# A change to a kernel

A Trainium2 kernel in Tile. Each change is traced through the code before it is run; then its result is given, and at the end why.

## The inputs

From the reference program:

~~~python
D_MODEL = 2048
BATCH = 1
SEQ = 128
DEPTH = 1
DEC_BATCH = 1
DEC_SEQ = 512
PAST_LEN = 128
GRID_W = 64
MLA_HEADS = 8
QK_NOPE = 128
QK_ROPE = 64
V_HEAD = 128
Q_LORA = 512
KV_LORA = 256
MLA_WIDTH = MLA_HEADS * V_HEAD
ROPE_AXIS_FREQS = QK_ROPE // 4
ROPE_THETA = 10000.0
Q_BLOCK = 128
RWKV_HEADS = 16
RWKV_HEAD = 64
RWKV_WIDTH = RWKV_HEADS * RWKV_HEAD
DECAY_LORA = 64
ICLR_LORA = 64
GATE_LORA = 128
MIX_WIDTH = MLA_WIDTH + RWKV_WIDTH
OFF_KV = Q_LORA
OFF_KR = OFF_KV + KV_LORA
OFF_RW = OFF_KR + QK_ROPE
RW_COLS = 3 * RWKV_WIDTH + DECAY_LORA + ICLR_LORA + GATE_LORA
IN_COLS = OFF_RW + RW_COLS
D_FF = ((8 * D_MODEL + 3 * 256 - 1) // (3 * 256)) * 256
LN_EPS = 1e-5
RMS_EPS = 1e-6
GN_EPS = 64e-5
ALPHA = (2.0 * DEPTH) ** 0.25
BETA = (8.0 * DEPTH) ** -0.25
kernel_name = "hymba_mla_rwkv7_flow_step"
F32 = jnp.float32
~~~

The reference program's inputs, by name, type and shape:

~~~text
x_prompt: float32 [1, 128, 2048]
x_sample: float32 [1, 512, 2048]
cache_ckv: float32 [1, 1, 128, 256]
cache_krope: float32 [1, 1, 128, 64]
state_wkv_fwd: float32 [1, 1, 16, 64, 64]
state_wkv_bwd: float32 [1, 1, 16, 64, 64]
c: float32 [1, 2048]
c_ctx: float32 [2048]
w_mod: float32 [1, 2048, 12288]
b_mod: float32 [1, 12288]
w_in: float32 [1, 2048, 4160]
q_norm_g: float32 [1, 512]
kv_norm_g: float32 [1, 256]
w_uq: float32 [1, 512, 1536]
w_uk: float32 [1, 256, 1024]
w_uv: float32 [1, 256, 1024]
tok_shift_mu: float32 [1, 3328]
w0_fwd: float32 [1, 1024]
w_up_fwd: float32 [1, 64, 1024]
a0_fwd: float32 [1, 1024]
a_up_fwd: float32 [1, 64, 1024]
w0_bwd: float32 [1, 1024]
w_up_bwd: float32 [1, 64, 1024]
a0_bwd: float32 [1, 1024]
a_up_bwd: float32 [1, 64, 1024]
g_up: float32 [1, 128, 1024]
k_k: float32 [1, 1024]
k_a: float32 [1, 1024]
r_k: float32 [1, 1024]
gn_g: float32 [1, 1024]
gn_b: float32 [1, 1024]
w_out: float32 [1, 2048, 2048]
ln1_g: float32 [1, 2048]
ln1_b: float32 [1, 2048]
w_ffn_gate: float32 [1, 2048, 5632]
w_ffn_up: float32 [1, 2048, 5632]
w_ffn_down: float32 [1, 5632, 2048]
ln2_g: float32 [1, 2048]
ln2_b: float32 [1, 2048]
~~~

## The kernel

This version passes the check below. Parts that the changes do not touch are left out, as marked.

~~~python
import math
from contextlib import ExitStack
import concourse.bass as bass
import concourse.tile as tile
from concourse import mybir
from concourse._compat import with_exitstack
F32 = mybir.dt.float32
F32R = mybir.dt.float32r
AF = mybir.ActivationFunctionType
ALU = mybir.AluOpType
AX = mybir.AxisListType
PSUM = bass.MemoryType.PSUM
P = 128
NS = 512
NP = 128
NT = NS + NP
HN = NT // 2
NK = NT + NP
HK = NK // 2
D = 2048
KT = D // P
FF = 5632
NFF = FF // P
NPAIR = 8
C = 64
NCH = NT // C
NWIN = 33
ALPHA = 2.0 ** 0.25
LN_EPS = 1e-5
RMS_EPS = 1e-6
GN_EPS = 64e-5
EXPH = math.exp(-0.5)
VEC = {}
_off = 0
for _n, _w in (("bmod", 192), ("qg", 4), ("kvg", 2), ("mu", 26), ("w0", 16), ("a0", 16), ("kk", 8), ("ka", 8),
               ("rk", 8), ("gng", 8), ("gnb", 8), ("ln1g", 16), ("ln1b", 16), ("ln2g", 16), ("ln2b", 16)):
    VEC[_n] = (_off, _w)
    _off += _w
NV = _off
CST = {}
_off = 0
for _n, _w in (("ident", 128), ("gmask", 128), ("lmask", 32), ("par", 2), ("blk", 128), ("cen", 128), ("blk2", 2), ("sel", 2),
               ("ones", 1), ("rot", 128), ("rst", 320)):
    CST[_n] = (_off, _w)
    _off += _w
NC_ = _off
N_S = 12
N_E = 3
N_W = 6
HSC = 1.2
N_RAW = 4
N_WS = 2
N_PART = 6
W_HOP = 1.6
M_HOP = 5.0
N_A = 20
N_K = 9
N_F = 63
N_Q = 4
N_R = 10
NORM1 = "TG"
NORM2 = "GTGV"
class Tensor:
    def __init__(self, eng):
        self.eng, self.now = eng, 0.0
    def matmul(self, out, lhsT, rhs, start, stop):
        n = 1
        for s in rhs.shape[1:]:
            n *= s
        k, m = lhsT.shape[0], lhsT.shape[-1]
        if rhs.dtype == F32R and n >= 256:
            t = n
        else:
            t = 4 * max(n, 16) * (0.25 if m <= 32 and n > 64 else 0.7 if m <= 32 else 0.8 if m <= 64 else 1.0)
        self.now += t / 2400.0
        self.eng.matmul(out, lhsT, rhs, start=start, stop=stop)
    def transpose(self, out, x, ident):
        self.now += 0.11
        self.eng.transpose(out, x, ident)
class Job:
    def __init__(self, gen, rank):
        self.gen, self.rank, self.ready, self.done, self.result = gen, rank, 0.0, False, None
class Jobs:
    def __init__(self, pe):
        self.pe, self.live = pe, []
    def spawn(self, gen, rank):
        job = Job(gen, rank)
        job.ready = self.pe.now
        self.live.append(job)
        return job
    def step(self):
        free = [j for j in self.live if not isinstance(j.ready, Job) or j.ready.done]
        for j in free:
            if isinstance(j.ready, Job):
                j.ready = self.pe.now
        now = max(self.pe.now, min(j.ready for j in free))
        job = min((j for j in free if j.ready <= now), key=lambda j: j.rank)
        self.pe.now = now
        try:
            w = next(job.gen)
            job.ready = w if isinstance(w, Job) else self.pe.now + w
        except StopIteration as e:
            job.done, job.result = True, e.value
            self.live.remove(job)
    def run(self, until=None):
        while self.live and not (until and until.done):
            self.step()
@with_exitstack
def step_kernel(ctx: ExitStack, tc: tile.TileContext, a: dict, o: dict, upto: int = 99, npairs: int = NPAIR, dbg=None):
    nc = tc.nc
    V, A, G, DMA = nc.vector, nc.scalar, nc.gpsimd, nc.sync
    T = Tensor(nc.tensor)
    cp = ctx.enter_context(tc.tile_pool(name="cp", bufs=1))
    sctx = ExitStack()
    sp = sctx.enter_context(tc.tile_pool(name="sp", bufs=1))
    acc_ps = sctx.enter_context(tc.tile_pool(name="accps", bufs=2, space=PSUM))
    m_ps = sctx.enter_context(tc.tile_pool(name="mps", bufs=3, space=PSUM))
    dram = ctx.enter_context(tc.tile_pool(name="dram", bufs=1, space=bass.MemoryType.DRAM))
    uid = [0]
    def nm(s):
        uid[0] += 1
        return f"{s}_{uid[0]}"
    def tile_(name, n, tag, bufs, dtype=F32):
        return sp.tile([P, n], dtype, tag=tag, name=nm(name), bufs=bufs)
    rctx = ExitStack()
    rp = rctx.enter_context(tc.tile_pool(name="rp", bufs=1))
    def rtile(name, n, tag, bufs, dtype=F32):
        return rp.tile([P, n], dtype, tag=tag, name=nm(name), bufs=bufs)
    def slot(name, dtype=F32):
        return rtile(name, NT, "s", N_S, dtype)
    def edge(name):
        return tile_(name, 644, "e", N_E)
    def half(name):
        return rtile(name, HN, "h", 1)
    def half5(name):
        return rtile(name, 512, "h5", 4)
    def small(name, n=16):
        return tile_(name, n, "sm", 16)
    def acc():
        return acc_ps.tile([P, 2, 512], F32, tag="acc", name=nm("acc"))
    def mps():
        return m_ps.tile([P, 512], F32, tag="m", name=nm("m"))
    def xps():
        return m_ps.tile([P, 512], F32, tag="x", name=nm("x"), bufs=1)
    vec = cp.tile([P, NV], F32, name="vec")
    DMA.dma_start(out=vec, in_=a["vecs"])
    cst = sp.tile([P, NC_], F32, name="cst")
    DMA.dma_start(out=cst, in_=a["consts"])
    def vcol(name, i=0, n=1):
        return vec[:, VEC[name][0] + i: VEC[name][0] + i + n]
    def con(name):
        return cst[:, CST[name][0]: CST[name][0] + CST[name][1]]
    ident = con("ident")
    mhalf = cp.tile([P, 16], F32, name="mhalf")
    G.memset(mhalf, -0.5)
    def tt(eng, out, x, y, op):
        eng.tensor_tensor(out=out, in0=x, in1=y, op=op)
    def ts(eng, out, x, s1, s2=None, op0=ALU.mult, op1=ALU.add):
        if s2 is None:
            eng.tensor_scalar(out=out, in0=x, scalar1=s1, scalar2=None, op0=op0)
        else:
            eng.tensor_scalar(out=out, in0=x, scalar1=s1, scalar2=s2, op0=op0, op1=op1)
    def stt(out, x, s, y, op0, op1):
        V.scalar_tensor_tensor(out=out, in0=x, scalar=s, in1=y, op0=op0, op1=op1)
    def act(out, x, f, bias=0.0, scale=1.0):
        A.activation(out, x, f, bias=bias, scale=scale)
    def derived(name, src, n, s1, s2):
        t = cp.tile([P, n], F32, name=name)
        ts(V, t, src, s1, s2)
        return t
    mu_h = derived("mu_h", vcol("mu", 0, 26), 26, 0.5, 0.0)
    mu_c = derived("mu_c", vcol("mu", 0, 26), 26, -1.0, 1.0)
    w0_h = derived("w0_h", vcol("w0", 0, 16), 16, 0.5, 0.0)
    a0_h = derived("a0_h", vcol("a0", 0, 16), 16, 0.5, 0.0)
    ka_h = derived("ka_h", vcol("ka", 0, 8), 8, 0.5, 0.0)
    ka_c = derived("ka_c", vcol("ka", 0, 8), 8, -0.5, 1.0)
    def load_raw(src):
        raw = tile_("raw", 512, "raw", N_RAW)[:, :src.shape[-1]]
        DMA.dma_start(out=raw, in_=src)
        return raw
    def split_w(r):
        n = r.shape[-1]
        hi = tile_("whi", 512, "whi", N_WS, F32R)[:, :n]
        lo = tile_("wlo", 512, "wlo", N_WS, F32R)[:, :n]
        A.copy(hi, r)
        tt(V, lo, r, hi.bitcast(F32), ALU.subtract)
        return hi, lo
    def split_x(x, mk, n=NT):
        hi, lo = mk("xh", F32R), mk("xl", F32R)
        A.copy(hi[:, :n], x)
        tt(V, lo[:, :n], x, hi[:, :n].bitcast(F32), ALU.subtract)
        return hi, lo
    def mm3(ps, w, cols, x, first, last):
        (wh, wl), (xh, xl) = w, x
        for i, (ww, xx) in enumerate(((wh, xh), (wh, xl), (wl, xh))):
            for h in range(2):
                T.matmul(ps[:, h, :HN], ww[:, cols: cols + P], xx[:, h * HN: h * HN + HN],
                         start=first and i == 0, stop=last and i == 2)
            yield 0.0
    def granule(ps, w, g, xs):
        for k in range(4):
            kt = g * 4 + k
            yield from mm3(ps, w, k * P, xs[kt], kt == 0, kt == len(xs) - 1)
    class Weights:
        def __init__(self, srcs):
            self.srcs = iter(srcs)
            self.raw, self.ahead = None, None
            self.get()
            self.get()
        def get(self):
            w, self.ahead = self.ahead, None if self.raw is None else split_w(self.raw)
            src = next(self.srcs, None)
            self.raw = None if src is None else load_raw(src)
            return w
    def big(ps, ws, xs):
        for g in range(len(xs) // 4):
            yield from granule(ps, ws.get(), g, xs)
    def tiles(srcs, n, g0=0):
        return (src[g0 + g] for src in srcs for g in range(n))
    def run(gen):
        for _ in gen:
            pass
    def pv(ps):
        return ps[:, :, :HN]
    def sv(s):
        return s[:, :NT].rearrange("p (h n) -> p h n", h=2)
    mod = cp.tile([P, 96, 2], F32, name="mod")
    def wmod_pairs(n):
        for k in range(0, KT, 2):
            raw = rtile("wm", 2 * NT, "w", N_W)[:, :1024].rearrange("p (k c) -> p k c", k=2)
            DMA.dma_start(out=raw, in_=a["w_mod"][n, k: k + 2].rearrange("k p c -> p k c"))
            yield raw[:, 0]
            yield raw[:, 1]
    def wmod_ahead(n):
        raw = [load_raw(a["w_mod"][n, kt]) for kt in range(2)]
        for kt in range(KT):
            yield raw.pop(0)
            if kt + 2 < KT:
                raw.append(load_raw(a["w_mod"][n, kt + 2]))
    def wmod_chunk(n, raws=wmod_ahead):
        ps = xps()
        for kt, raw in enumerate(raws(n)):
# ... lines 243 to 261 left out
    def mcol(kind, kt, cond):
        return mod[:, kind * 16 + kt, cond: cond + 1]
    def modulate(x, h, mk, ks, kc, kt):
        ts(V, h[:, :NS], x[:, :NS], mcol(kc, kt, 0), mcol(ks, kt, 0))
        ts(V, h[:, NS:NT], x[:, NS:NT], mcol(kc, kt, 1), mcol(ks, kt, 1))
        return split_x(h[:, :NT], mk)
    hctx = ExitStack()
    hp = hctx.enter_context(tc.tile_pool(name="hp", bufs=1))
    ct = hp.tile([P, KT, 2], F32, name="ct")
    DMA.dma_start(out=ct, in_=a["cT"])
    cs = hp.tile([P, KT, 32], F32, name="cs")
    G.memset(cs, 0.0)
    ctt = hp.tile([P, KT, 2], F32, name="ctt")
# ... lines 275 to 277 left out
    def hslot(name, dtype=F32):
        return hp.tile([P, NT], dtype, tag="hs", name=nm(name), bufs=32)
    rkv_d = [[dram.tile([P, NT], F32, name=f"rkv{i}{j}") for j in range(3)] for i in range(npairs)]
    att_d = [dram.tile([P, NT], F32, name=f"att{j}") for j in range(7)]
    mix_d = [dram.tile([P, NT], F32, name=f"mix{j}") for j in range(16)]
    x2_d = [dram.tile([P, NT], F32, name=f"xx{j}") for j in range(16)]
    def long(name):
        return rtile(name, 2 * NT, "w", N_W)
# ... lines 286 to 299 left out
    xw, xa, xl = (rp.tile([P, NT], F32R, name=n) for n in ("xw", "xa", "xl"))
    sg_d = dram.tile([P, NT], F32, name="sg_d")
# ... lines 302 to 304 left out
    order = ExitStack()
    order.enter_context(tc.manual_schedule(engines={mybir.EngineType.PE}))
    def first_mods():
        for n in range(4):
            yield from wmod_chunk(n, wmod_pairs)
            yield from wmod_chunk(4 + n, wmod_pairs)
            for kt in range(4 * n, 4 * n + 4):
                x, h = slot("x"), edge("h")
                DMA.dma_start(out=x, in_=a["xT"][kt])
                h1.append(modulate(x, h, hslot, 0, 1, kt))
    done = {"pair": 0}
    def shifted(f, p0, p1, mk=edge):
        i, j = divmod(f - 2, 3)
        for cols, t in token_shift(p0, p1, f, mk):
            DMA.dma_start(out=rkv_d[i][j][:, cols], in_=t)
        done["pair"] = (f - 1) // 3
    def low_rank():
        for cols, t in token_shift(ps0[:, 0, :HN], ps0[:, 1, :HN], 0):
            act(t[0:64], t[0:64], AF.Tanh)
            t2 = long("tx")[:, cols]
            DMA.dma_start(out=t2[64:128], in_=t[0:64])
            DMA.dma_start(out=t2[0:64], in_=t[64:128])
            A.copy(xw[0:64, cols], t[0:64])
            A.copy(xw[64:128, cols], t2[64:128])
            A.copy(xa[0:64, cols], t2[0:64])
            A.copy(xa[64:128, cols], t[64:128])
            tt(V, xl[0:64, cols], t[0:64], xw[0:64, cols].bitcast(F32), ALU.subtract)
            tt(V, xl[64:128, cols], t[64:128], xa[64:128, cols].bitcast(F32), ALU.subtract)
    def gate_input():
        for cols, t in token_shift(ps1[:, 0, :HN], ps1[:, 1, :HN], 1):
            act(t, t, AF.Tanh, scale=0.5)
            ts(V, t, t, 0.5, 0.5)
            DMA.dma_start(out=sg_d[:, cols], in_=t)
# ... lines 338 to 383 left out
    def rows(h):
        return slice(64 * h, 64 * h + 64)
    def ch(t):
        return t.rearrange("p (c t) -> p c t", t=C)
    def cc(e):
        return slice(e * C, e * C + C)
    def hrow(h):
        return rows(1 - h)
    def wide(name):
        return rtile(name, 2 * NT, "w", N_W).rearrange("p (c b t) -> p c b t", b=2, t=C)
    def h10(t):
        return t.rearrange("p (c t) -> p c t", t=32)
    nd_bufs = [rp.tile([P, 512], F32, name=f"nd{i}") for i in range(1)]
    u_bufs = [rp.tile([P, NT], F32, name=f"uf{i}") for i in range(1)]
# ... lines 398 to 407 left out
        tb = rtile("it", 272, "it", 1)
# ... lines 409 to 442 left out
        def d32(lhs, rhs):
            ps = mps()
            for e, b in blocks:
                pr = slice(32 * b, 32 * b + 32)
                T.matmul(ps[pr, 32 * e: 32 * e + 32], lhs(pr, e, b), rhs[pr, e, :], start=True, stop=True)
            return h10(ps[:, :HN])
# ... lines 449 to 478 left out
    SPL = ((0, 384), (384, 256))
    def stat_cols(sq, rhs, n, bank=mps):
        ps = bank()
        for c in range(5):
            T.matmul(ps[:, c * n: c * n + n], sq[:, c * P: c * P + P], rhs, start=True, stop=True)
        return ps
    def spread(st, n, ps2=None):
        outs = []
        w_ = P // n
        for q, (c0, w) in enumerate(SPL):
            ps = mps() if ps2 is None else ps2[:, q, :]
            for j in range(w // P):
                c = c0 // P + j
                for e in range(n):
                    lhs = st[:, c * n + e: c * n + e + 1].broadcast_to([P, w_])
                    T.matmul(ps[w_ * e: w_ * e + w_, j * P: j * P + P], lhs, ident, start=True, stop=True)
            outs.append(ps)
        return outs
    def rpow(src, n, eps, scale, floor=False):
        st = small("st")
        if floor:
            ts(V, st[:, :n], src, eps, None, ALU.max)
        else:
            ts(V, st[:, :n], src, scale, eps)
        rt = small("rt")
        tt(G, rt[:, :n], st[:, :n], mhalf[:, :n], ALU.pow)
        return rt
    def nat(d, j):
        h = j if d == 0 else 1 - j
        return slice(h * HN, h * HN + HN)
    def view(t, d, j):
        v = t[:, nat(d, j)]
        return v if d == 0 else v[:, ::-1]
    def rwkv_load(i):
        sh = {"carry": rtile("cy", 2 * C, "cy", 1)}
        raw = load_raw(a["lora"][i])
# ... lines 515 to 533 left out
    HV = [slice(0, HN), slice(HN, NT)]
# ... lines 535 to 569 left out
    def rwkv_prep(i, j, sh, u):
        r, kk = sh["r"], sh["kk"]
        ld, ta, dd, nb = (u.pop(n) for n in ("ld", "ta", "dd", "nb"))
        nk = u["nk"] = wide("nk")
        pr = u["pr"] = [wide("pr") for _ in range(2)]
        dd5 = ch(dd)
        for h in range(2):
            rh = rows(h)
            stt(nk[rh, :, h, :], ch(nb)[rh], -0.5, ch(ld)[rh], ALU.mult, ALU.mult)
            tt(V, nk[rh, :, 1 - h, :], ch(ta)[rh], ch(ld)[rh], ALU.mult)
            for d in range(2):
                es = slice(5 * d, 5 * d + 5)
                kv_, rv_ = (ch(t[rh, nat(d, j)]) for t in (kk, r))
                if d == 1:
                    kv_, rv_ = kv_[:, ::-1, ::-1], rv_[:, ::-1, ::-1]
                tt(V, pr[h][rh, es, 0, 1:C], kv_[:, :, 1:C], dd5[rh, es, 0:C - 1], ALU.mult)
                A.copy(pr[h][rh, es, 0, 0:1], kv_[:, :, 0:1])
                tt(G, pr[h][rh, es, 1, :], rv_, dd5[rh, es, :], ALU.mult)
        vr = u["vr"] = half("vr")
        A.copy(vr, view(sh["v"], 1, j))
        yield HOP["vr"]
    def rwkv_grams(i, j, sh, u):
        nk, pr, v = u["nk"], u["pr"], sh["v"]
        sv_, zv, bk = u["sv"], u["zv"], u["bk"] = wide("sv"), wide("zv"), wide("bk")
        for d in range(2):
            src = v[:, nat(0, j)] if d == 0 else u["vr"]
            es = slice(5 * d, 5 * d + 5)
            ps = mps()
            for c in range(5):
                for h in range(2):
                    T.matmul(ps[hrow(h), cc(c)], src[rows(h), cc(c)], ident[rows(h), rows(h)], start=True, stop=True)
            for h in range(2):
                A.copy(sv_[hrow(h), es, h, :], ch(ps[hrow(h), :HN]))
                V.tensor_copy(zv[hrow(h), es, h, :], ch(ps[hrow(h), :HN]))
            yield 0.0
        yield HOP["nk"]
        for e0, n in EG:
            ps = mps()
            for e in range(n):
                T.transpose(ps[:, e * P: e * P + P], nk[:, e0 + e].rearrange("p b t -> p (b t)"), ident)
            A.copy(bk[:, e0: e0 + n].rearrange("p c b t -> p (c b t)"), ps[:, :n * P])
            yield 0.0
        yield HOP["pr"]
        mab, mrb = u["mab"], u["mrb"] = ch(slot("mab")), ch(slot("mrb"))
        for e0, n in EG:
            es = slice(e0, e0 + n)
            for h in range(2):
                ps = mps()
                for e in range(n):
                    T.matmul(ps[:, e * P: e * P + P], nk[rows(h), e0 + e].rearrange("p b t -> p (b t)"),
                             pr[h][rows(h), e0 + e].rearrange("p b t -> p (b t)"), start=True, stop=True)
                ps4 = ps[:, :n * P].rearrange("p (c b t) -> p c b t", b=2, t=C)
                q = 1 - h
                A.copy(mab[rows(h), es], ps4[rows(h), :, 0, :])
                tt(V, pr[h][rows(q), es].rearrange("p c b t -> p c (b t)"),
                   ps4[rows(q)].rearrange("p c b t -> p c (b t)"),
                   con("gmask")[rows(q)].unsqueeze(1).broadcast_to([C, n, P]), ALU.mult)
                tt(V, mrb[rows(h), es], ps4[rows(h), :, 1, :],
                   con("gmask")[rows(h), C:].unsqueeze(1).broadcast_to([C, n, C]), ALU.mult)
                yield HOP["gram"]
    EG = ((0, 4), (4, 4), (8, 2))
    AFTER = {(0, 0): ("next", "next", "next", "next", "carry"), (0, 1): ("next", "final", "next", "next", "carry"),
             (1, 0): ("next", "next", None, "next", "final"), (1, 1): ("next", "next", "next", "next", None)}
    def rwkv_chain(i, j, sh, u):
        sv_, zv, bk, mrb, pr, dc, cy = u["sv"], u["zv"], u["bk"], u["mrb"], u["pr"], u["dc"], sh["carry"]
        def lanes(t, h, e):
            return t[rows(h), e: e + 6: 5, h, :]
        def lane2(t, h):
            return t[rows(h), :2 * C].rearrange("p (d v) -> p d v", v=C)
        if j == 0:
            sh["fs"] = rtile("fs", 2 * C, "fs", 2)
            sh["y"] = slot("y")
        for h in range(2):
            if j == 0:
                for d, e in ((0, 0), (1, 7)):
                    DMA.dma_start(out=sv_[rows(h), e, h, :], in_=a["states"][d, i, rows(h)])
                G.memset(sv_[rows(h), 5, h, :], 0.0)
            else:
                G.tensor_copy(lanes(sv_, h, 0), lane2(cy, h))
                G.memset(sv_[rows(h), 3, h, :], 0.0)
        for e in range(5):
            px = mps()
            for d in range(2):
                for h in range(2):
                    T.matmul(px[rows(h), cc(d)], pr[h][:, 5 * d + e, 0, :], sv_[:, 5 * d + e, h, :], start=True, stop=True)
            xs = rtile("xs", 2 * C, "xs", 2)
            A.copy(xs, px[:, :2 * C])
            yield HOP["x"]
            psg = mps()
            for d in range(2):
                for h in range(2):
                    T.matmul(psg[rows(h), cc(d)], u["u"][rows(h), cc(5 * d + e)], xs[rows(h), cc(d)], start=True, stop=True)
            A.copy(lanes(zv, 0, e), lane2(psg, 0))
            V.tensor_copy(lanes(zv, 1, e), lane2(psg, 1))
            yield HOP["s"]
            to = [AFTER[j, d][e] for d in range(2)]
            ds = [d for d in range(2) if to[d]]
            pn = mps()
            for d in ds:
                for h in range(2):
                    T.matmul(pn[rows(h), cc(d)], bk[:, 5 * d + e, h, :], zv[:, 5 * d + e, h, :], start=True, stop=True)
            sd = rtile("sd", 2 * C, "xs", 2)
            n = len(ds)
            for h in range(2):
                rh = rows(h)
                es = slice(5 * ds[0] + e, 5 * ds[-1] + e + 1, 5)
                dv = slice(ds[0] * C, ds[-1] * C + C)
                s2 = sd[rh, dv].rearrange("p (d v) -> p d v", v=C)
                tt(V, s2, pn[rh, dv].rearrange("p (d v) -> p d v", v=C), sv_[rh, es, h, :], ALU.add)
                dcb = dc[rh, es].unsqueeze(2).broadcast_to([C, n, C])
                if len(set(to[d] for d in ds)) == 1:
                    dst = lanes(sv_, h, e + 1) if to[ds[0]] == "next" and n == 2 else \
                        sv_[rh, 5 * ds[0] + e + 1: 5 * ds[0] + e + 2, h, :] if to[ds[0]] == "next" else \
                        (cy if to[ds[0]] == "carry" else sh["fs"])[rh, dv].rearrange("p (d v) -> p d v", v=C)
                    tt(V, dst, s2, dcb, ALU.mult)
                else:
                    for q, d in enumerate(ds):
                        dst = sv_[rh, 5 * d + e + 1, h, :] if to[d] == "next" else sh["fs"][rh, cc(d)]
                        tt(V, dst, s2[:, q], dcb[:, q], ALU.mult)
            yield HOP["p"] if e < 4 else 0.0
        if j == 1:
            DMA.dma_start(out=o["states"][i], in_=sh["fs"])
        y = sh["y"]
        for d in range(2):
            ps = mps()
            for c in range(5):
                e = 5 * d + c
                oc, ms = (c, slice(0, C)) if d == 0 else (4 - c, slice(None, None, -1))
                for h in range(2):
                    T.matmul(ps[rows(h), cc(oc)], sv_[:, e, h, :], pr[h][:, e, 1, :][:, ms], start=True, stop=False)
                for h in range(2):
                    T.matmul(ps[rows(h), cc(oc)], zv[rows(h), e, h, :], mrb[rows(h), e, :][:, ms], start=False, stop=True)
            if j == 0:
                A.copy(y[:, nat(d, j)], ps[:, :HN])
            else:
                tt(V, y[:, nat(d, j)], ps[:, :HN], y[:, nat(d, j)], ALU.add)
            yield 0.0
    def rwkv_bonus(i, sh):
        r, v, ks = (sh[n] for n in ("r", "v", "ks"))
        stt(ks, ks, vcol("rk", i), r, ALU.mult, ALU.mult)
        yield HOP["p"]
        for hs in HV:
            ps = mps()
            T.matmul(ps[:, :HN], con("blk"), ks[:, hs], start=True, stop=True)
            tt(V, ks[:, hs], ps[:, :HN], v[:, hs], ALU.mult)
            yield HOP["bank"]
    def rwkv_post(i, sh):
        ks, y = sh["ks"], sh["y"]
        gw = rtile("gw", P, "gw", 1)
        DMA.dma_start(out=gw, in_=a["g_up"][i])
        ysq, sg = slot("ysq"), slot("sg")
        DMA.dma_start(out=sg, in_=sg_d)
        for hs in HV:
            ps = mps()
            T.matmul(ps[:, :HN], con("cen"), y[:, hs], start=True, stop=True)
            act(ysq[:, hs], ps[:, :HN], AF.Square)
            V.tensor_copy(y[:, hs], ps[:, :HN])
            yield HOP["bank"]
        yield HOP["x"]
        ss = stat_cols(ysq, con("blk2"), 2)
        rn = rpow(ss[:, :10], 10, GN_EPS, 1.0 / 64)
        yield HOP["pow"]
        for (c0, w), ps in zip(SPL, spread(rn, 2)):
            tt(V, y[:, c0: c0 + w], y[:, c0: c0 + w], ps[:, :w], ALU.mult)
        act(y, y, AF.Identity, bias=vcol("gnb", i), scale=vcol("gng", i))
        tt(G, y, y, ks, ALU.add)
        for hs in HV:
            ps = mps()
            T.matmul(ps[:, :HN], gw, sg[:, hs], start=True, stop=True)
            tt(V, y[:, hs], y[:, hs], ps[:, :HN], ALU.mult)
            yield HOP["bank"]
        DMA.dma_start(out=mix_d[8 + i], in_=y)
    def rwkv():
        def start(i):
            while done["pair"] <= i:
                yield 1.0
            sh = yield from rwkv_load(i)
            u = yield from rwkv_decays(i, 0, sh)
            return sh, u
        def beside_first(i, sh, last):
            if last:
                yield from rwkv_post(*last)
            return sh, (yield from rwkv_decays(i, 1, sh))
        def beside_second(i, sh):
            yield from rwkv_bonus(i, sh)
            if i + 1 < npairs:
                return (yield from start(i + 1))
        sh, u = yield from start(0)
        last = None
        for i in range(npairs):
            for j in range(2):
                yield from rwkv_prep(i, j, sh, u)
                yield from rwkv_grams(i, j, sh, u)
                side = jobs.spawn(beside_second(i, sh) if j else beside_first(i, sh, last), 1)
                u["u"] = yield from inverse(u["mab"])
                yield from rwkv_chain(i, j, sh, u)
                last = (i, sh)
                yield side
                if side.result:
                    sh, u = side.result
        yield from rwkv_post(*last)
    def wmods(first):
        yield first
        for n in range(8, 24):
            yield from wmod_chunk(n)
    HOP = {"load": 4.0, "pow": 3.2, "bank": 0.3, "vr": 1.0, "nk": 2.0, "pr": 2.0, "gram": 0.3, "inv": 12.0, "d32": 1.0,
           "d32b": 1.6, "d64": 1.2, "x": 0.4, "s": 0.5, "p": 0.9}
    HOP = {k: v * HSC for k, v in HOP.items()}
    mods = jobs.spawn(first_mods(), 2)
    if upto >= 2:
        jobs.spawn(rwkv(), 0)
    mg = jobs.spawn(main(), 4)
    if upto >= 3:
        wm = jobs.spawn(wmods(mods), 2)
    jobs.run(mg)
    if upto >= 3:
        jobs.run(wm)
    hctx.close()
    if upto < 3:
        jobs.run()
        order.close()
        if dbg and "rw" in dbg:
            t = edge("dbg")
            DMA.dma_start(out=t[:, :NT], in_=mix_d[8])
            DMA.dma_start(out=dbg["rw"], in_=t[:, :NT])
        rctx.close()
        return
    SCALE = 1.0 / math.sqrt(192.0)
    actx = ExitStack()
    wctx = ExitStack()
    ap_ = actx.enter_context(tc.tile_pool(name="ap", bufs=1, reuse_waits="tile"))
    def aslot(name, dtype=F32):
        return ap_.tile([P, NT], dtype, tag="as", name=nm(name), bufs=N_A)
    def kslot(name, dtype=F32):
        return ap_.tile([P, NK], dtype, tag="ak", name=nm(name), bufs=N_K)
    def rms(j0, n, gname, width, mk):
        raw = []
        ssum = aslot("ssum")
        for j in range(n):
            t = mk("araw")
            DMA.dma_start(out=t[:, :NT], in_=att_d[j0 + j])
            raw.append(t)
            if j == 0:
                act(ssum, t[:, :NT], AF.Square)
            else:
                q = aslot("q2")
                act(q, t[:, :NT], AF.Square)
                tt(G, ssum, ssum, q, ALU.add)
        yield 5.0
        ss = stat_cols(ssum, con("ones"), 1, xps)
        rn = rpow(ss[:, :5], 5, RMS_EPS, 1.0 / width)
        yield 3.2
        pss = spread(rn, 1, acc())
        for j in range(n):
            for (c0, w), ps in zip(SPL, pss):
                stt(raw[j][:, c0: c0 + w], raw[j][:, c0: c0 + w], vcol(gname, j), ps[:, :w], ALU.mult, ALU.mult)
        return raw
    def attention():
        qn = [split_x(t, aslot) for t in (yield from rms(0, 4, "qg", 512, aslot))]
        ckv = yield from rms(4, 2, "kvg", 256, kslot)
        cks = []
        for j in range(2):
            c = ckv[j]
            A.copy(c[:, NT:NK], c[:, NS:NT])
            DMA.dma_start(out=o["ckv"][j], in_=c[:, NT:NK])
            DMA.dma_start(out=c[:, NS:NT], in_=a["ckv_c"][:, j, :])
            hi, lo = kslot("ch", F32R), kslot("cl", F32R)
            A.copy(hi, c)
            tt(V, lo, c, hi.bitcast(F32), ALU.subtract)
            cks.append((hi, lo))
        del ckv, c
        cosn, sinn = edge("cos"), edge("sin")
        DMA.dma_start(out=cosn[:, :NS], in_=a["rope"][0])
        DMA.dma_start(out=sinn[:, :NS], in_=a["rope"][1])
        def rope(x):
            ps = mps()
            T.matmul(ps, con("rot"), x[:, :NS], start=True, stop=True)
            t = aslot("rp")
            tt(V, t[:, :NS], ps, sinn[:, :NS], ALU.mult)
            tt(G, x[:, :NS], x[:, :NS], cosn[:, :NS], ALU.mult)
            tt(V, x[:, :NS], x[:, :NS], t[:, :NS], ALU.add)
        krs = kslot("krs")
        DMA.dma_start(out=krs[:, :NS], in_=att_d[6][:, :NS])
        DMA.dma_start(out=krs[:, NS:NT], in_=a["kr_c"])
        DMA.dma_start(out=krs[:, NT:NK], in_=att_d[6][:, NS:NT])
        DMA.dma_start(out=o["krope"], in_=krs[0:64, NT:NK])
        yield 6.0
        rope(krs)
        yield 0.0
        aw = Weights([x for i in range(4) for x in (a["w_uq"][8 + i], a["w_uv"][i], a["w_uq"][2 * i], a["w_uk"][2 * i],
                                                    a["w_uq"][2 * i + 1], a["w_uk"][2 * i + 1])])
        def uq():
            ps = acc()
            w = aw.get()
            for k in range(4):
                yield from mm3(ps, w, k * P, qn[k], k == 0, k == 3)
            q = aslot("q")
            act(sv(q), pv(ps), AF.Copy, scale=SCALE)
            return q
        def keys():
            wh, wl = aw.get()
            ps = acc()
            for k in range(2):
                xh, xl_ = cks[k]
                for i, (w, x) in enumerate(((wh, xh), (wh, xl_), (wl, xh))):
                    for h in range(2):
                        T.matmul(ps[:, h, :HK], w[:, k * P: k * P + P], x[:, h * HK: h * HK + HK], start=k + i == 0, stop=k * i == 2)
                    yield 0.0
            kT = kslot("kT")
            A.copy(kT.rearrange("p (h n) -> p h n", h=2), ps[:, :, :HK])
            return kT
        def values_of_pair():
            wh, wl = aw.get()
            vs = [kslot("vS"), kslot("vS")]
            for c0, n in ((0, 4), (4, 2)):
                ps = acc()
                for c in range(n):
                    i = 0
                    for k in range(2):
                        ws_ = slice(256 * k, 256 * k + 256)
                        ks_ = slice((c0 + c) * P, (c0 + c) * P + P)
                        for x, w in ((cks[k][0], wh), (cks[k][1], wh), (cks[k][0], wl)):
                            T.matmul(ps[:, c // 2, 256 * (c % 2): 256 * (c % 2) + 256], x[:, ks_], w[:, ws_], start=i == 0, stop=i == 5)
                            i += 1
                    yield 0.0
                for h in range(2):
                    (V.tensor_copy if h else A.copy)(
                        vs[h][:, c0 * P: (c0 + n) * P].rearrange("p (q c d) -> p q c d", q=n // 2, c=2),
                        ps[:, :n // 2, :].rearrange("p q (c h d) -> p q c h d", c=2, h=2)[:, :, :, h, :])
            return vs
        def softmax(ps, p):
            sm = small("smx")
            V.tensor_reduce(out=sm[:, 0:1], in_=ps, op=ALU.max, axis=AX.XY, negate=True)
            A.activation(p, ps, AF.Exp, bias=sm[:, 0:1], scale=1.0, accum_out=sm[:, 1:2])
            V.reciprocal(sm[:, 2:3], sm[:, 1:2])
            return sm[:, 2:3]
        heads = {}
        def prepare(hd):
            if hd % 2 == 0:
                qr = yield from uq()
                vs = yield from values_of_pair()
                rope(qr)
            else:
                qr, vs = (heads[hd - 1][n] for n in ("qr", "vs"))
            q = yield from uq()
            kT = yield from keys()
            heads[hd] = dict(q=q, qr=qr, kT=kT, vs=vs, vS=vs[hd % 2], out=aslot("att"))
        def scores(hd, qb):
            hh, rr = heads[hd], rows(hd % 2)
            qs = slice(qb * P, qb * P + P)
            ps = acc()
            for hf in range(2):
                hs = slice(hf * HN, hf * HN + HN)
                T.matmul(ps[:, hf, :HN], hh["q"][:, qs], hh["kT"][:, hs], start=True, stop=False)
                T.matmul(ps[:, hf, :HN], hh["qr"][rr, qs], krs[rr, hs], start=False, stop=True)
                yield 0.0
            p = aslot("P")
            rc = softmax(pv(ps), sv(p))
            ts(G, p, p, rc, 0.0)
            return p
        def prompt_scores(hd):
            hh, rr = heads[hd], rows(hd % 2)
            ps = mps()
            T.matmul(ps[:, :P], hh["q"][:, NS:NT], hh["kT"][:, NT:NK], start=True, stop=False)
            T.matmul(ps[:, :P], hh["qr"][rr, NS:NT], krs[rr, NT:NK], start=False, stop=True)
            p = hh["pp"] = ap_.tile([P, 2 * P], F32, tag="pp", name=nm("pp"), bufs=1)
            rc = softmax(ps[:, :P].unsqueeze(1), p[:, :P].unsqueeze(1))
            ts(G, p[:, :P], p[:, :P], rc, 0.0)
        def prompt_turn(hd):
            p = heads[hd]["pp"]
            ps = mps()
            T.transpose(ps[:, :P], p[:, :P], ident)
            A.copy(p[:, P:2 * P], ps[:, :P])
        def prompt_values(hd):
            hh = heads[hd]
            ps = mps()
            T.matmul(ps[:, :P], hh["vS"][:, NT:NK], hh["pp"][:, P:2 * P], start=True, stop=True)
            A.copy(hh["out"][:, NS:NT], ps[:, :P])
        def turned(p):
            pt = aslot("PT")
            pp = acc()
            for h_, (c0, w) in enumerate(SPL):
                for c in range(w // P):
                    T.transpose(pp[:, h_, c * P: c * P + P], p[:, c0 + c * P: c0 + c * P + P], ident)
            for h_, (c0, w) in enumerate(SPL):
                (V.tensor_copy if h_ else A.copy)(pt[:, c0: c0 + w], pp[:, h_, :w])
            return pt
        def values(hd, qb, pt):
            hh = heads[hd]
            qs = slice(qb * P, qb * P + P)
            if qb == 0:
                hh["po"] = xps()
            for c in range(5):
                T.matmul(hh["po"][:, qs], hh["vS"][:, c * P: c * P + P], pt[:, c * P: c * P + P], start=c == 0, stop=c == 4)
            if qb == 3:
                A.copy(hh["out"][:, :NS], hh["po"])
                DMA.dma_start(out=mix_d[hd], in_=hh["out"])
        yield from prepare(0)
        ps_ = [(yield from scores(0, 0)), (yield from scores(0, 1))]
        for n in range(32):
            hd, qb = divmod(n, 4)
            if n + 2 >= 32:
                yield 3.0
            pt = turned(ps_.pop(0))
            yield 0.0
            if qb == 1 and hd < 7:
                yield from prepare(hd + 1)
            if n + 2 < 32:
                ps_.append((yield from scores(*divmod(n + 2, 4))))
            if qb < 3:
                (prompt_scores, prompt_turn, prompt_values)[qb](hd)
            if n + 2 >= 32:
                yield 1.5
            values(hd, qb, pt)
            yield 0.0
    def gated(ps, f, kind, res, out):
        g = [mcol(kind, f, cnd) for cnd in range(2)]
        stt(out[:, 0:320], ps[:, 0, :320], g[0], res[:, 0:320], ALU.mult, ALU.add)
        stt(out[:, 320:512], ps[:, 1, :192], g[0], res[:, 320:512], ALU.mult, ALU.add)
        stt(out[:, 512:640], ps[:, 1, 192:320], g[1], res[:, 512:640], ALU.mult, ALU.add)
    def wout_half():
        wp = wctx.enter_context(tc.tile_pool(name="wp", bufs=1, reuse_waits="tile"))
        def wslot(name, dtype=F32, tag="ws", bufs=16):
            return wp.tile([P, NT], dtype, tag=tag, name=nm(name), bufs=bufs)
        ms = []
        for j in range(8):
            t = wslot("mx", F32, "wx", 4)
            DMA.dma_start(out=t, in_=mix_d[j])
            ms.append(split_x(t, wslot))
        ws = Weights(tiles([a["w_out"][f] for f in range(KT)], 2))
        yield 3.0
        for f in range(KT):
            x = wslot("xr", F32, "wx", 4)
            DMA.dma_start(out=x, in_=a["xT"][f])
            ps = acc()
            yield from big(ps, ws, ms)
            gated(ps, f, 2, x, x)
            DMA.dma_start(out=x2_d[f], in_=x)
    def second():
        yield from attention()
        actx.close()
        yield from wout_half()
    jobs.spawn(second(), 3)
    jobs.run()
    order.close()
    wctx.close()
    rctx.close()
    if dbg and "mix" in dbg:
        for j in range(16):
            t = edge("dbg")
            DMA.dma_start(out=t[:, :NT], in_=mix_d[j])
            DMA.dma_start(out=dbg["mix"][j], in_=t[:, :NT])
    sctx.close()
    if upto < 4:
        return
    fp = ctx.enter_context(tc.tile_pool(name="fp", bufs=1, reuse_waits="tile"))
    b_ps = ctx.enter_context(tc.tile_pool(name="bps", bufs=8, space=PSUM))
    def ftile(name, n, tag, bufs, dtype=F32):
        return fp.tile([P, n], dtype, tag=tag, name=nm(name), bufs=bufs)
    def fslot(name, dtype=F32):
        return ftile(name, NT, "fs", N_F, dtype)
    def tmp(name, dtype=F32):
        return ftile(name, HN, "ev", 8, dtype)
    def bank():
        return b_ps.tile([P, 512], F32, tag="b", name=nm("b"))
    idn = fp.tile([P, P], F32, name="idn")
    DMA.dma_start(out=idn, in_=a["consts"][:, CST["ident"][0]: CST["ident"][0] + P])
    one = fp.tile([P, P], F32, name="one")
    G.memset(one, 1.0)
    H1, H2 = slice(0, HN), slice(HN, NT)
    def split_to(x, hi, lo):
        A.copy(hi, x)
        tt(V, lo, x, hi.bitcast(F32), ALU.subtract)
    def operands(n, first, eng=V):
        out = [None] * n
        def second(b1, b2):
            p1, h2_, l2_ = fslot("p1", F32R), fslot("p2", F32R), fslot("p2", F32R)
            split_to(b1[:, H1], p1[:, H1], p1[:, H2])
            tt(G, b1[:, H1], b1[:, H2], b1[:, H1], ALU.subtract)
            split_to(b2, h2_, l2_)
            tt(G, b1[:, H2], b2[:, H2], b1[:, H2], ALU.subtract)
            return b1, b2, p1, h2_, l2_
        def third(b1, b2, p1, h2_, l2_):
            ht, lt, hu, lu = fslot("t1", F32R), fslot("t1", F32R), fslot("t2", F32R), fslot("t2", F32R)
            split_to(b1, ht, lt)
            tt(eng, b2[:, H2], b2[:, H2], b1[:, H1], ALU.subtract)
            tt(eng, b2[:, H1], b2[:, H1], b2[:, H2], ALU.subtract)
            split_to(b2, hu, lu)
            return {1: (p1[:, H1], p1[:, H2]), 2: (h2_[:, H1], l2_[:, H1]), 3: (h2_[:, H2], l2_[:, H2]),
                    5: (ht[:, H1], lt[:, H1]), 7: (ht[:, H2], lt[:, H2]), 6: (hu[:, H2], lu[:, H2]), 4: (hu[:, H1], lu[:, H1])}
        for t in range(n + 2):
            if t < n:
                out[t] = first(t)
            if 0 <= t - 1 < n:
                out[t - 1] = second(*out[t - 1])
            if 0 <= t - 2 < n:
                out[t - 2] = third(*out[t - 2])
        return out
    ORDER = (1, 6, 7, 5, 2, 4, 3)
    class Quads:
        def __init__(self, gen):
            self.gen = gen(self)
            self.buf = []
            for _ in range(N_Q - 1):
                self.push()
        def push(self):
            u = next(self.gen, None)
            if u is not None:
                self.buf.append(u)
        def get(self):
            self.push()
            return self.buf.pop(0)
        def load(self, src):
            w = src.shape[-1]
            raw = ftile("raw", 512, "raw", N_R)[:, :w]
            DMA.dma_start(out=raw, in_=src)
            return raw
        def split(self, r):
            w = r.shape[-1]
            hi, lo = ftile("qh", 512, "qh", N_Q, F32R)[:, :w], ftile("ql", 512, "ql", N_Q, F32R)[:, :w]
            split_to(r, hi, lo)
            return hi, lo
        def plain(self, srcs):
            raw = []
            srcs = list(srcs)
            for n in range(len(srcs) + 4):
                if n < len(srcs):
                    raw.append(self.load(srcs[n]))
                if n >= 4:
                    yield self.split(raw.pop(0))
        def units(self, pairs):
            nxt = None
            for n, src in enumerate(pairs):
                ng = src.shape[1]
                gs = range(ng)
                q = nxt or {}
                nxt = {}
                for k in (0, 2, 3, 1):
                    for g in gs:
                        if (k, g) not in q:
                            q[k, g] = self.load(src[k, g])
                def ahead(k):
                    if n + 1 < len(pairs):
                        for g in range(pairs[n + 1].shape[1]):
                            nxt[k, g] = self.load(pairs[n + 1][k, g])
                for g in gs:
                    yield self.split(q[0, g])
                s3 = {}
                for g in gs:
                    s3[g] = ftile("raw", 512, "raw", N_R)[:, :src.shape[-1]]
                    tt(G, s3[g], q[0, g], q[2, g], ALU.subtract)
                    tt(V, q[2, g], q[2, g], q[3, g], ALU.add)
                    tt(V, q[0, g], q[2, g], q[0, g], ALU.subtract)
                    yield self.split(q[0, g])
                for g in gs:
                    yield self.split(s3.pop(g))
                ahead(0)
                for g in gs:
                    yield self.split(q.pop((2, g)))
                ahead(2)
                for g in gs:
                    yield self.split(q[1, g])
                    tt(G, q[1, g], q[1, g], q.pop((0, g)), ALU.subtract)
                for g in gs:
                    yield self.split(q.pop((3, g)))
                ahead(3)
                for g in gs:
                    yield self.split(q.pop((1, g)))
                ahead(1)
    def strassen(qs, ops, ng, out):
        npr = len(ops) // ng
        for m in ORDER:
            ps = bank()[:, :HN]
            for g in range(ng):
                wh, wl = qs.get()
                for k in range(npr):
                    xh, xl_ = ops[g * npr + k][m]
                    cs_ = slice(k * P, k * P + P)
                    for i, (w, x) in enumerate(((wh, xh), (wh, xl_), (wl, xh))):
                        T.matmul(ps, w[:, cs_], x, start=i + k + g == 0, stop=i == 2 and k == npr - 1 and g == ng - 1)
            if m == 1:
                u1 = tmp("u1")
                A.copy(u1, ps)
            elif m == 6:
                u2 = tmp("u2")
                tt(V, u2, ps, u1, ALU.add)
            elif m == 7:
                u3 = tmp("u3")
                tt(V, u3, ps, u2, ALU.add)
            elif m == 5:
                tt(V, u2, ps, u2, ALU.add)
                out(1, 1, ps, u3)
            else:
                out(*{2: (0, 0, ps, u1), 4: (1, 0, ps, u3), 3: (0, 1, ps, u2)}[m])
    def gated(kind, f, zz):
        def out(m, n, ps, u):
            c = tmp("c")
            tt(V, c, ps, u, ALU.add)
            for o_, w, cnd in ((0, 192, 0), (192, 128, 1)) if n else ((0, HN, 0),):
                z = zz[m][:, n * HN + o_: n * HN + o_ + w]
                stt(z, c[:, o_: o_ + w], mcol(kind, f + m, cnd), z, ALU.mult, ALU.add)
        return out
    class Norm:
        def __init__(self):
            self.s1 = self.s2 = self.c = None
        def add(self, z):
            if self.c is None:
                self.c = fslot("nc")
                for hs in (H1, H2):
                    ps = bank()
                    T.matmul(ps[:, :HN], one, z[:, hs], start=True, stop=True)
                    act(self.c[:, hs], ps[:, :HN], AF.Copy, scale=1.0 / P)
                self.s1, self.s2 = fslot("ns1"), fslot("ns2")
                tt(V, self.s1, z, self.c, ALU.subtract)
                act(self.s2, self.s1, AF.Square)
            else:
                d, q = fslot("nd"), fslot("nq")
                tt(V, d, z, self.c, ALU.subtract)
                act(q, d, AF.Square)
                tt(G, self.s1, self.s1, d, ALU.add)
                tt(V, self.s2, self.s2, q, ALU.add)
        def done(self, eps):
# ... lines 1192 to 1213 left out
    def normed(z, how, mean, rstd):
        if how != "T":
            tt(G if how == "G" else V, z, z, mean, ALU.add)
            tt(V, z, z, rstd, ALU.mult)
            return
        for hs in (H1, H2):
            ps = bank()[:, :HN]
            T.matmul(ps, idn, z[:, hs], start=True, stop=False)
            T.matmul(ps, one[0:1, :], mean[0:1, hs], start=False, stop=True)
            tt(V, z[:, hs], ps, rstd[:, hs], ALU.mult)
    NF2 = NFF // 2
    h_d = [dram.tile([P, NT], F32, name=f"hd{j}") for j in range(NFF)]
    z_d = [dram.tile([P, NT], F32, name=f"zd{j}") for j in range(16)]
# ... lines 1227 to 1231 left out
    def sequence(q):
        yield from q.plain(a["w_out"][f][2 + g] for f in range(KT) for g in range(2))
        yield from q.units(w_pairs)
    qs = Quads(sequence)
    def loaded(src, name):
        t = fslot(name)
        DMA.dma_start(out=t, in_=src)
        return t
# ... lines 1240 to 1293 left out
        def gate(m, n, ps, u):
            t = s[m][:, n * HN: n * HN + HN]
            tt(V, t, ps, u, ALU.add)
            act(t, t, AF.Silu)
        def up(m, n, ps, u):
            t, c = s[m][:, n * HN: n * HN + HN], tmp("c")
            tt(V, c, ps, u, ALU.add)
            tt(G, t, t, c, ALU.mult)
# ... lines 1302 to 1328 left out
def _constants():
    import numpy as np
    c = np.zeros((P, NC_), np.float32)
    def put(name, m):
        c[:, CST[name][0]: CST[name][0] + CST[name][1]] = m
# ... lines 1334 to 1360 left out
    cos = np.tile(np.cos(ang.astype(np.float64)).T, (4, 1))
    sin = np.tile(np.sin(ang.astype(np.float64)).T, (4, 1))
# ... lines 1363 to 1372 left out
    def ftiles(w):
        k, f = w.shape
        return ca(w.reshape(k // 512, 4, P, f // P, P).transpose(3, 0, 2, 1, 4).reshape(f // P, k // 512, P, 512))
# ... lines 1376 to 1378 left out
    def rw_order(m):
        parts = [m[..., 3072:3200], m[..., 3200:3328]]
        for i in range(NPAIR):
            parts += [m[..., 1024 * j + P * i: 1024 * j + P * i + P] for j in range(3)]
        return parts
    out["w_in"] = ftiles(np.concatenate(rw_order(rw) + [q, kv, kr, kr], 1))
    def cols(v):
        return v.reshape(-1, P).T
# ... lines 1387 to 1408 left out
    def quads(w, n):
        k, f = w.shape
        w = w.reshape(k // (2 * n * P), n, 2, P, f // (2 * P), 2, P)
        return ca(w.transpose(4, 5, 2, 0, 3, 1, 6).reshape(f // (2 * P), 4, k // (2 * n * P), P, n * P))
# ... lines 1413 to 1420 left out
_OUTS = {"yT": (KT, P, NT), "ckv": (2, P, P), "krope": (64, P), "states": (NPAIR, P, 2, C)}
def kernel(**inputs):
# ... lines 1423 to 1427 left out
    for name, v in _layout(inputs).items():
        arrays[f"in_{name}_dram"] = v
        a[name] = nc.dram_tensor(f"in_{name}_dram", v.shape, F32, kind="ExternalInput").ap()
    for name, shape in _OUTS.items():
        o[name] = nc.dram_tensor(f"out_{name}_dram", shape, F32, kind="ExternalOutput").ap()
# ... lines 1433 to 1442 left out
~~~

## The check

Each version is built for the chip and then run in the instruction-level simulator with its race detector on. The run must end, and the outputs must be finite and agree with the reference within bounds. A version can fail by a data race, a semaphore race, a deadlock, NaN or inf, wrong values, a read of memory that it has not written, or a refusal by the build. The simulator fills memory that was never written with NaN and refuses most reads of bytes that still belong to an earlier tile. Tile gives a tile its slot at its first write; tiles of one tag take their slots in the order in which the code first writes them, while other ready work may be reordered; a deadlock over slots is found when the kernel is built. The race detector takes semaphore waits and drains, with what follows from them, as order. Queue order serves between TensorE's matmuls and transposes, except in the row-tile case below; on another engine it does not order a compute instruction's write after an earlier compute instruction's read, whatever the distance. It also counts as data races, when nothing orders them, two engines on one PSUM bank and 32-partition quadrant, reads included; two matmuls from different row tiles of one tiling mode into one bank and quadrant; and two Pool instructions in which different Q7 cores both read or both write the same 16 partitions, the cores being counted from each operand's start partition. A wait on an engine's compute instruction covers its earlier compute instructions. Most reads of SBUF or PSUM bytes last written under another tensor's name are refused, padding included.

## Change 1, to the kernel above

~~~diff
--- before.py
+++ after.py
@@ -53,8 +53,8 @@
 N_PART = 6
 W_HOP = 1.6
 M_HOP = 5.0
-N_A = 20
-N_K = 9
+N_A = 18
+N_K = 8
 N_F = 63
 N_Q = 4
 N_R = 10
@@ -1023,7 +1023,7 @@
     if upto < 4:
         return
     fp = ctx.enter_context(tc.tile_pool(name="fp", bufs=1, reuse_waits="tile"))
-    b_ps = ctx.enter_context(tc.tile_pool(name="bps", bufs=8, space=PSUM))
+    b_ps = ctx.enter_context(tc.tile_pool(name="bps", bufs=8, space=PSUM, reuse_waits="tile"))
     def ftile(name, n, tag, bufs, dtype=F32):
         return fp.tile([P, n], dtype, tag=tag, name=nm(name), bufs=bufs)
     def fslot(name, dtype=F32):
~~~

### Trace

1. The diff, hunk by hunk.
 - Hunk 1: `N_A` goes from 20 to 18, the slots of tag "as" (`aslot`, [P, 640] each). `N_K` goes from 9 to 8, the slots of tag "ak" (`kslot`, [P, 768] each). Both live in pool `ap`.
 - Hunk 2: `b_ps`, 8 PSUM banks of tag "b" in the last stage, gains `reuse_waits="tile"`.

2. How slots of "ak" come free. `heads[hd]` keeps every `kT` and `vs` in Python to the end: 8 `kT`, 8 `vs` tiles, 4 `cks` and `krs` make 21, yet 9 slots served. A slot therefore returns after the tile's last accessor, not when its name dies. TensorE's order is fixed as written, because `order.enter_context(tc.manual_schedule(engines={mybir.EngineType.PE}))` is open until after `jobs.run()`.

3. "ak", first trips. The raw `ckv` takes 2 slots and the four `hi`/`lo` tiles take 4, total 6. The raw pair ends with its splits and its `o["ckv"]` DMA. `krs` makes 7 at most. The four `cks` tiles are read by every later `keys()` and `values_of_pair()`, and `krs` by every `scores`, so 5 stay for nearly the whole of attention. `prepare(0)` adds two `vs` and `kT0`: 8 live. That fits 8 exactly.

4. "ak" at n=1: does `kT1` stop anything? `prepare(1)` comes before `scores(0, 3)`, so `kT0` is still live and `kT1` would be the ninth tile. `A.copy(kT..., ps[:, :, :HK])` must wait, holding one of the two `acc` buffers. `scores(0, 3)` then takes the other buffer, which `uq` has freed with its `act` into `q`. After those matmuls `kT0` has no reader left (`prompt_scores(0)` ran at n=0), and `kT1` takes its slot. This point closes: one delayed copy costs one `acc` buffer only.

5. "ak" at n=5 (hd=1, qb=1): `yield from prepare(hd + 1)` is `prepare(2)`, an even head, so it makes a new pair of `vs`. Live before it:
 - four `cks` tiles and `krs`: 5;
 - `vs[1]` of the first pair, read by `values(1, 1)` to `values(1, 3)` and `prompt_values(1)`, all later: 6;
 - `kT1`, read by `scores(1, 3)`, issued after `prepare(2)` through `divmod(n + 2, 4)`: 7.
 `kT0` and the old `vs[0]` are done (last reads at n=1 and n=3). One slot of 8 is free.

6. Inside `values_of_pair()` of that trip. The first group (c0=0, n=4) fills an `acc` tile. The copy with h=0 goes to the new `vs[0]`, the eighth tile. The copy with h=1, a `V.tensor_copy`, is the first write of the new `vs[1]`, the ninth tile; it waits, and its source `ps` stays held. The second group (c0=4, n=2) takes the other `acc` buffer; its h=1 copy writes the same `vs[1]` tile, so that buffer is held too. Tag "acc" has `bufs=2`, both now occupied.

7. Can TensorE get past this? `rope(qr)` uses `mps`, so it goes through. Next in `prepare(2)` is `q = yield from uq()`, whose `ps = acc()` needs a third buffer. Its matmuls cannot start until an `acc` buffer is freed, which needs the new `vs[1]` to have a slot. That slot comes from `kT1`, after `scores(1, 3)`, or from the old `vs[1]`, after `values(1, 3)`. Both are TensorE work behind `uq()` in the fixed order. Other engines being free to reorder does not matter, and another job's matmuls read none of the seven tiles. The cycle is closed.

8. Check against the old count. With 9 slots the new `vs` pair takes the eighth and ninth; only `kT2` waits, holding one `acc` buffer while `scores(1, 3)` uses the other, as in step 4. So 9 agrees with the passing code, and 8 is one short.

9. "as" with 18. At n=5: eight `qn` parts, `qr`, `q1`, one PT and one waiting P make 12; the new `qr`, the rope temporary, the new `q` and the next P bring 16. `out` of head 1 is first written at n=6, and by then the temporary is gone. The start holds 4 raw tiles plus 8 splits and two sums, at most 14. No shortage shows here.

10. Hunk 2: bank shapes, tag and count stay; only reuse waits are named differently. The printed lines do not define that option. It acts after attention, so it cannot be met first.

11. Weighing. The slot cycle at `prepare(2)` rests on TensorE's fixed order and on counts that no schedule of the other engines changes. The forecast is a deadlock over slots, expected to be found at build.

Verdict before the run: it deadlocks (chance of passing: 4 in 100).

### Result

The version deadlocked.

~~~text
DeadlockException: Deadlock detected!
Tile gw_2744_15732 (needed by I-15733, InstDMACopy from kernel.py::719) is waiting for a slot of tag 'gw' of pool 'rp' (bufs=1); all of that tag's slots are held by gw_2400_13823.
Tile vr_2517_14534 (needed by I-14535, InstTensorCopy from kernel.py::589) is waiting for a slot of tag 'h' of pool 'rp' (bufs=1); all of that tag's slots are held by vr_2342_13570.
Tile vS_2223_12871 (needed by I-12919, InstTensorCopy from kernel.py::896) is waiting for a slot of tag 'ak' of pool 'ap' (bufs=8); all of that tag's slots are held by ch_2003_11750, ch_2005_11757, cl_2004_11751, cl_2006_11758, kT_2139_12455, krs_2009_11765, vS_2056_11945, vS_2222_12870.
Tile acc_2237_12941 (needed by I-12948, InstMatmult from kernel.py::76) is waiting for a slot of tag 'acc' of pool 'accps' (bufs=2); all of that tag's slots are held by acc_2224_12872, acc_2234_12920.
Tile whi_2245_12984 (needed by I-12986, InstTensorCopy from kernel.py::185) is waiting for a slot of tag 'whi' of pool 'sp' (bufs=2); all of that tag's slots are held by whi_2219_12864, whi_2238_12942.
Tile raw_2384_13771 (needed by I-13772, InstDMACopy from kernel.py::179) is waiting for a slot of tag 'raw' of pool 'sp' (bufs=4); all of that tag's slots are held by raw_2240_12946, raw_2247_12988, raw_2310_13369, raw_2321_13430.
Tile it_2554_14728 (needed by I-14729, InstMemset from kernel.py::409) is waiting for a slot of tag 'it' of pool 'rp' (bufs=1); all of that tag's slots are held by it_2385_13781.
If the tiles on a line above must be live at the same time, raise bufs= for their tag or give some of them another tag.
  line 1433, in kernel: with tile.TileContext(nc, schedule_with_timeline_sim=True) as tc:
~~~

## Trying a fix

Steps 5 to 7 found it: `vS_2223_12871` is the ninth "ak" tile; its unfinished copies hold `acc_2224_12872` and `acc_2234_12920`, blocking `acc_2237_12941`. `scores(2, 0)` needs `krs`, four `cks` tiles, old `vs[1]`, both new `vs` and `kT2`: nine, however `prepare(2)` is placed. Thus `N_K = 8` is at fault.

~~~diff
--- before.py
+++ after.py
@@ -55,5 +55,5 @@
 M_HOP = 5.0
 N_A = 18
-N_K = 8
+N_K = 9
 N_F = 63
 N_Q = 4
~~~

With nine slots both new `vs` tiles fit, and only `kT2` waits, keeping one `acc` buffer while `scores(1, 3)` uses the other. `N_A = 18` stays above the 16 counted, and pool `ap` remains smaller than before the change. The remaining risk is `reuse_waits="tile"` on `b_ps`, which the build never reached in the failed run: its first writes must wait for the earlier PSUM tiles on their banks. Chance of passing: 85 in 100.

The patched version passed the check.

The run confirms that nine "ak" slots close the deadlock and that `N_A = 18` and the `b_ps` option pass alongside; the patched version was not run on a chip. The patch cures the fault and gives up the "ak" cut. "`scores(2, 0)` needs" is false for the `vs` tiles and `cks`: it reads `kT2` and `krs`, the rest are live. Moving `values_of_pair()` out of `prepare(2)`, past `values(1, 3)`, is another place, untested.

## Why change 1 failed

The deciding rule has two parts. That a tile takes its slot at its first write is in the check's text. That the slot is held until the tile's last accessor is step 2's inference from 21 tiles in 9 slots, and both runs fit it. Before the change the ninth "ak" slot protected these lines: it took the second new `vs`, so no more than one `acc` buffer was kept from TensorE's fixed order.

On a chip. The build stops while the instructions are being ordered, so no program exists and nothing reaches a chip.

The trace in hindsight. Steps 5 to 7 decided it, and the message bears out their count. Step 8's account of 9 slots agrees with the pass. Step 9's finding that 18 "as" slots suffice is borne out for this check, because the patched version keeps `N_A = 18`. Step 10's doubt about `reuse_waits="tile"` on `b_ps` is settled for this check in the same way. The trace named no second fault, and none showed.

To carry over. When `bufs` of a tag is cut under a fixed TensorE order, count the tiles at the trip where those still live and the new ones together are most (here an even head's `prepare` after the first), and follow which PSUM buffers a blocked evacuation copy keeps from the matmuls that would free a slot.
